# Two-layer hybrid trunk of attention, convolution, RWKV and gated feed-forward

A Trainium2 kernel in raw Bass, and a series of changes to it. Each change is traced through the code, then its result is given.

Each engine runs its own instruction stream, and explicit semaphores order the streams; `LAYERS` is 2, and the `rwkv` part of a layer makes `FT` = 4 trips over `f`, counted by `it`. Weight chunks arrive by DMA in the eight slots of `rawW`, the scalar engine copies each into `hiW`, the vector engine writes the remainder into `loW`, and the tensor engine's matmuls accumulate in eight PSUM banks. In `rwkv` the scalar engine applies sigmoids and exponentials, the vector engine does most elementwise steps, and the pool engine builds `s0bd`, `AC` and `CT` and raises `nrm` and `yy[2]` to a power. The `Steps` counters order vector instructions against each other, and waits with thresholds such as `it + 1` order one engine against another. `phase_end` drains an engine, announces it, and waits for the other engines.

## The inputs

The reference program's inputs, by name, type and shape:

~~~text
x_prompt: float32 [1, 128, 2048]
x_sample: float32 [1, 128, 2048]
cache_k: float32 [1, 2, 128, 2, 128]
cache_v: float32 [1, 2, 128, 2, 128]
state_rwkv: float32 [1, 2, 2, 8, 64, 64]
c: float32 [1, 2048]
c_ctx: float32 [2048]
w_ada: float32 [2, 2048, 12288]
b_ada: float32 [2, 12288]
norm_g: float32 [2, 4, 2048]
w_in: float32 [2, 2048, 4768]
q_norm: float32 [2, 128]
k_norm: float32 [2, 128]
conv_w: float32 [2, 3, 512]
rwkv_mu: float32 [2, 1696]
rwkv_w0: float32 [2, 2, 512]
rwkv_w_up: float32 [2, 2, 32, 512]
rwkv_a0: float32 [2, 2, 512]
rwkv_a_up: float32 [2, 2, 32, 512]
rwkv_g_up: float32 [2, 96, 512]
rwkv_k_k: float32 [2, 512]
rwkv_k_a: float32 [2, 512]
rwkv_r_k: float32 [2, 8, 64]
rwkv_ln_g: float32 [2, 512]
rwkv_ln_b: float32 [2, 512]
w_out: float32 [2, 2048, 2048]
w_gate: float32 [2, 2048, 5632]
w_up: float32 [2, 2048, 5632]
w_down: float32 [2, 5632, 2048]
~~~

## The kernel

This version passes the check below. Parts that the changes do not touch are left out, as marked.

~~~python
from contextlib import ExitStack
import numpy as np
import concourse.bass as bass
from concourse import mybir
F32 = mybir.dt.float32
F32R = mybir.dt.float32r
U32 = mybir.dt.uint32
ALU = mybir.AluOpType
ACT = mybir.ActivationFunctionType
AX = mybir.AxisListType.X
P = 128
LAYERS = 2
D = 2048
KT = D // P
NW = 512
HD = 128
NH, NKV = 8, 2
D_QK = (NH + NKV) * HD
D_ATT = D_QK + NKV * HD
D_CONV = 512
D_RW = 512
RW_HEADS, RH = 8, 64
FT = D_RW // P
OFF_CONV = D_ATT
OFF_RW = OFF_CONV + 3 * D_CONV
RANK, GATE_RANK = 32, 96
D_RWIN = 3 * D_RW + 2 * RANK + GATE_RANK
D_IN = OFF_RW + D_RWIN
D_FF = 5632
EPS, GN_EPS, KK_EPS = 1e-6, 64e-5, 1e-12
ALPHA = float(np.exp(-0.5))
SCALE = float(HD) ** -0.5
HALF = P // 2
LEVELS = 6
CPT = KT // 2
LEAD = 4
SLOTS = 2 * LEAD
WIN_TILES = -(-D_IN // NW)
WIN_LAST = D_IN - (WIN_TILES - 1) * NW
OUT_TILES = D // NW
FF_TILES = D_FF // NW
Q_ADA01 = 0
Q_WIN = Q_ADA01 + 8 * 2
Q_ADA2 = Q_WIN + WIN_TILES * 2
Q_WOUT = Q_ADA2 + 16 * 2
Q_FFN = Q_WOUT + OUT_TILES * 2
Q_LAYER = Q_FFN + FF_TILES * 6
C_ID, C_BO, C_BM, C_LV = 0, 128, 256, 384
C_I2 = C_LV + LEVELS * HALF
C_TRI = C_I2 + HALF
C_COS = C_TRI + 2 * 256
C_SIN = C_COS + P
C_SELT = C_SIN + P
C_ONE = C_SELT + 2
C_HALF = C_ONE + P
C_ALL = C_HALF + 1
COL_MU, COL_W0, COL_A0, COL_KK, COL_KA, COL_RK, COL_LG, COL_LB, COL_CV = 0, 14, 22, 30, 34, 38, 42, 46, 50
ROWS_P = 62
COL_NG = ROWS_P
COL_B = COL_NG + 4 * KT
COLS = COL_B + 6 * KT
VSTEPS, FSTEPS = 74, 25
BARS = 9
def constants():
    c = np.zeros((P, C_ALL), np.float32)
    i = np.arange(P)
    same = lambda b: (i[:, None] // b == i[None, :] // b).astype(np.float32)
    c[:, C_ID:C_ID + P] = np.eye(P)
    c[:, C_BO:C_BO + P] = same(RH)
    c[:, C_BM:C_BM + P] = same(RH) / RH
    for n in range(LEVELS):
        both = same(1 << n) - same(2 << n)
        c[:, C_LV + n * HALF:C_LV + (n + 1) * HALF] = np.concatenate([both[:HALF, :HALF]] * 2)
    c[:, C_I2:C_I2 + HALF] = np.concatenate([np.eye(HALF)] * 2)
    s, t = i[:, None], i[None, :]
    for d, (excl, incl) in enumerate([(s < t, s <= t), (s > t, s >= t)]):
        c[:, C_TRI + d * 256:C_TRI + d * 256 + P] = excl
        c[:, C_TRI + d * 256 + P:C_TRI + (d + 1) * 256] = incl
    half = HD // 2
    inv = (np.float32(1.0) / (np.float32(10000.0) ** (np.arange(0, half, 2, dtype=np.float32) / np.float32(half))))
    ar = (i // 64).astype(np.float32)[:, None] * inv
    ac = (i % 64).astype(np.float32)[:, None] * inv
    ang = np.concatenate([ar, ar, ac, ac], axis=-1).astype(np.float32)
    sign = np.repeat(np.array([-1, 1, -1, 1], np.float32), 32)
    c[:, C_COS:C_COS + P] = np.cos(ang)
    c[:, C_SIN:C_SIN + P] = np.sin(ang) * sign
    for row in range(4):
        c[row, C_SELT + row % 2] = 1
    c[:, C_ONE:C_ONE + P] = 1
    c[:, C_HALF] = -0.5
    return c
def hybrid_trunk(nc, A, O):
    ctx = ExitStack()
    with ctx:
        def sb(name, shape, dt=F32, at=ctx):
            return at.enter_context(nc.sbuf_tensor(name, shape, dt))
        def sem(name):
            return ctx.enter_context(nc.semaphore(name))
# ... lines 99 to 121 left out
        bank = [ctx.enter_context(nc.psum_tensor(f"bank{i}", [P, NW], F32)) for i in range(8)]
# ... lines 123 to 133 left out
        with ExitStack() as ph:
# ... lines 135 to 148 left out
            with ExitStack() as ph2:
                tmp3 = sb("tmp3", [P, 3, 2, P], F32, ph2)
                rkv = sb("rkv", [P, 3, 2, P], F32, ph2)
                kk = sb("kk", [P, 2, P], F32, ph2)
                ksq = sb("ksq", [P, 2, P], F32, ph2)
                nrm = sb("nrm", [P, 2, P], F32, ph2)
                xwa = sb("xwa", [64, 2, P], F32, ph2)
                xg = sb("xg", [GATE_RANK, 2, P], F32, ph2)
# ... lines 157 to 165 left out
                KR = sb("KR", [P, 2, 2, 2, P], F32, ph2)
                be = sb("be", [P, 2, 2, P], F32, ph2)
                ga = sb("ga", [P, 2, 2, P], F32, ph2)
                AE = sb("AE", [P, 2, 4, 256], F32, ph2)
                BF = sb("BF", [P, 2, 4, 256], F32, ph2)
                AC = sb("AC", [P, 2, 4, HALF], F32, ph2)
                X = sb("X", [P, 2, 4, P], F32, ph2)
                CT = sb("CT", [P, 2, 4, HALF], F32, ph2)
                U = sb("U", [P, 2, 4, HALF], F32, ph2)
                rows3 = sb("rows3", [4, NW], F32, ph2)
                Rs = sb("Rs", [P, 4, P], F32, ph2)
                SA = sb("SA", [P, 4, P], F32, ph2)
# ... lines 178 to 193 left out
        aa = [sa_[:, 2 + d].rearrange("p g t -> p (g t)") for d in range(2)]
        yy = sig + aa
        bg0 = kd
        bgt = cs[:].rearrange("p d g t -> p (d g t)")[:, 0:4 * P].rearrange("p (d n j) -> p d n j", d=2, n=2)
# ... lines 198 to 220 left out
        lr_mix, lr_act, ab_z = sem("lr_mix"), sem("lr_act"), sem("ab_z")
        rw_v, rw_sq, rw_nrm, rw_ns, rw_rs = sem("rw_v"), sem("rw_sq"), sem("rw_nrm"), sem("rw_ns"), sem("rw_rs")
        rw_stage, rw_lr, rw_sig, rw_aa = sem("rw_stage"), sem("rw_lr"), sem("rw_sig"), sem("rw_aa")
        rw_s0, rw_VS, rw_Vt, rw_c, rw_E = sem("rw_s0"), sem("rw_VS"), sem("rw_Vt"), sem("rw_c"), sem("rw_E")
# ... lines 225 to 230 left out
        rw_Y, rw_ST, rw_y, rw_mean, rw_yc, rw_y2 = (sem(n) for n in ("rw_Y", "rw_ST", "rw_y", "rw_mean", "rw_yc", "rw_y2"))
        rw_var, rw_vs, rw_vr, rw_o, rw_hi = (sem(n) for n in ("rw_var", "rw_vs", "rw_vr", "rw_o", "rw_hi"))
        ST_v, st_out, y_out = sem("ST_v"), sem("st_out"), sem("y_out")
        ff_s, ff_g, ff_u, ff_T, ff_hi, ff_lo, dn_out = (sem(n) for n in (
            "ff_s", "ff_g", "ff_u", "ff_T", "ff_hi", "ff_lo", "dn_out"))
        ENDS = {"pe": end_pe, "act": end_act, "dve": end_dve, "pool": end_pool}
        AB_BANK = (((4, 5), (6, 0)), ((1, 2), (3, 4)))
        halves = ((slice(0, HALF), slice(HALF, P)), (slice(HALF, P), slice(0, HALF)))
        def settle(eng):
            eng.sem_inc(passed, 1)
        def phase_end(eng, who, l, k):
            settle(eng)
            eng.drain().then_inc(ENDS[who], 1)
            for name, s in ENDS.items():
                if name != who:
                    eng.wait_ge(s, l * BARS + k + 1)
            settle(eng)
        class Steps:
            def __init__(self, eng, s, per):
                self.eng, self.s, self.per, self.n = eng, s, per, 0
            def start(self, it):
                self.base, self.n = it * self.per, 0
            def mark(self, ins):
                ins.then_inc(self.s, 1)
                self.n += 1
            def sync(self):
                self.eng.wait_ge(self.s, self.base + self.n)
            def step(self, ins):
                self.mark(ins)
                self.sync()
            def end(self):
                assert self.n == self.per, (self.n, self.per)
        def col1(c):
            return col[:, c:c + 1]
        def dyn(ap, start, size):
            return ap[:, bass.ds(start, size)]
# ... lines 267 to 274 left out
            def load(q, c, src, width=NW):
                sp.wait_ge(chunk_used, q * 4 + (c + 1))
                sp.dma_start(rawW[:, c % SLOTS, :, 0:width], src).then_inc(raw_full[c % SLOTS], 16)
            def load_tile(q, w, n0, width=NW):
                for c in range(CPT):
                    load(q, c, w[:, 2 * c:2 * c + 2, bass.ds(n0, width)], width)
            def load_down(q, w, j):
                for c in range(2 * OUT_TILES):
                    n0 = (c // 2) * NW
                    load(q, c, w[:, bass.ds(j * 4 + 2 * (c % 2), 2), n0:n0 + NW])
# ... lines 285 to 306 left out
        def _(act):
            def hi(q, c0, c1, width=NW):
                for c in range(c0, c1):
                    act.wait_ge(raw_full[c % SLOTS], q * 8 + 16 * (c // SLOTS + 1))
                    act.wait_ge(chunk_used, q * 4 + (c + 1 + SLOTS - LEAD))
                    act.activation(hiW[:, c % LEAD, :, 0:width], rawW[:, c % SLOTS, :, 0:width],
                                   ACT.Copy).then_inc(hi_ready, 1)
            def tile_done(q):
                act.wait_ge(chunk_used, q * 4 + (CPT + SLOTS))
            def evac(q, out, b, width=NW):
                tile_done(q)
                act.activation(out, bank[b][:, 0:width], ACT.Copy).then_inc(evac_s, 1)
            def ada(q):
                hi(q, 4, 12)
                hi(q + 2, 4, 12)
            def squares(xs, src):
                for g in range(2):
                    act.activation(xs[:, g], src[:, g], ACT.Square, accum_out=ss[:, g:g + 1]).then_inc(sq_in, 1)
            def norm(it, tf):
                for b in range(8):
                    g, kq = b % 2, b // 2
                    act.wait_ge(nt_f, it * 8 + (b + 1))
                    act.activation(actH[:, 4 * kq:4 * kq + 4, g * P:(g + 1) * P],
                                   tf[:, b % 2].rearrange("p (k t) -> p k t", k=4), ACT.Copy).then_inc(nt_hi, 1)
# ... lines 331 to 356 left out
            def conv(l):
                for g in range(2):
                    act.wait_ge(cv_T, l * 6 + (g + 1))
                    act.activation(chT[:, g], bank[4 + g][:].rearrange("p (f t) -> p f t", f=4), ACT.Copy).then_inc(cv_ch, 1)
                for g in range(2):
                    act.wait_ge(cv_out, l * 2 + (g + 1))
                    act.activation(actH[:, 8:12, g * P:(g + 1) * P], cv[:, :, g], ACT.Copy).then_inc(cv_hi, 1)
# ... lines 364 to 397 left out
                               bank[4][0:GATE_RANK, 256:512].rearrange("p (g t) -> p g t", g=2), ACT.Copy)
            def rwkv(l):
                act.wait_ge(lr_mix, l + 1)
                act.activation(xwa[0:32], xwa[0:32], ACT.Tanh)
                act.activation(xg[:], xg[:], ACT.Sigmoid).then_inc(lr_act, 1)
                with act.Fori(0, FT) as f:
                    it = act.snap(l * FT + f)
                    qa = act.snap(l * Q_LAYER + Q_ADA2 + f * 8)
                    act.activation(wS[:], wla[:, :, bass.ds(f * P, P)], ACT.Copy)
                    act.activation(gS[:], wg[:, bass.ds(f * P, P)], ACT.Copy).then_inc(rw_stage, 1)
                    act.wait_ge(rw_lo, it + 1)
                    act.wait_ge(rw_lr, it + 1)
                    for d in range(2):
                        e = act.activation(sig[d], bank[1][:, d * 256:(d + 1) * 256], ACT.Sigmoid,
                                           bias=dyn(col, f + (COL_W0 + 4 * d), 1))
                    e.then_inc(rw_sig, 1)
                    for d in range(2):
                        e = act.activation(aa[d], bank[2][:, d * 256:(d + 1) * 256], ACT.Sigmoid,
                                           bias=dyn(col, f + (COL_A0 + 4 * d), 1))
                    e.then_inc(rw_aa, 1)
                    act.wait_ge(rw_VS, it + 1)
                    act.activation(Vt[:], bank[3][:, 0:256].rearrange("p (g c) -> p g c", g=2), ACT.Copy).then_inc(rw_Vt, 1)
                    act.wait_ge(rw_c, it + 1)
                    for d in range(2):
                        for g in range(2):
                            n = 2 * d + g
                            act.activation(E1[:, d, g], cs[:, d, g], ACT.Exp, bias=amid[:, n:n + 1], scale=-ALPHA)
                            e = act.activation(E2[:, d, g], cs[:, d, g], ACT.Exp, bias=amid[:, 4 + n:5 + n], scale=ALPHA)
                    e.then_inc(rw_E, 1)
                    hi(qa, 4, 8)
                    act.wait_ge(rw_R, it + 1)
                    act.activation(Rs[:], bank[6][:].rearrange("p (n i) -> p n i", n=4), ACT.Copy).then_inc(rw_Rs, 1)
                    hi(qa, 8, 12)
                    def levels(n, q, first=False):
                        for w in range(2):
                            for d in range(2):
                                if w or not first:
                                    act.wait_ge(lv_U, n + (2 * w + d + 3))
                                    act.activation(U[:, d], bank[d][:, 0:4 * HALF].rearrange("p (s t) -> p s t", s=4),
                                                   ACT.Copy).then_inc(lv_Us, 1)
                            hi(q, 4 + 4 * w, 8 + 4 * w)
                            if w == 0 and first:
                                act.wait_ge(rw_bgT, it + 1)
                                act.activation(bgt, bank[7][:].rearrange("p (d n j) -> p d n j", d=2, n=2),
                                               ACT.Copy).then_inc(rw_bgs, 1)
                    levels(it * (2 * LEVELS), qa + 2, first=True)
                    with act.Fori(1, LEVELS // 2) as v:
                        levels(act.snap(it * (2 * LEVELS) + v * 4), act.snap(qa + 2 + v * 2))
                    for half, (done, said) in enumerate(((rw_S1, rw_S1s), (rw_SA, rw_SAs))):
                        act.wait_ge(done, it + 1)
                        for d in range(2):
                            hs = halves[d][half]
                            e = act.activation(SA[hs, 2 * d:2 * d + 2], bank[7][hs, 2 * d * P:(2 * d + 2) * P].rearrange(
                                "p (n i) -> p n i", n=2), ACT.Copy, scale=-1.0)
                        e.then_inc(said, 1)
                    act.wait_ge(rw_ST, it + 1)
                    act.activation(STs[:], bank[1][:, 0:2 * RH].rearrange("p (d j) -> p d j", d=2), ACT.Copy).then_inc(ST_v, 1)
                    act.wait_ge(ST_v, it + 1)
                    for d in range(2):
                        act.dma_start(O["new_rwkv"][0][l][d].rearrange("(f h) i j -> f (h i) j", h=2)[f],
                                      STs[:, d]).then_inc(st_out, 16)
                    act.wait_ge(rw_yc, it + 1)
                    act.activation(yy[1], yy[0], ACT.Square).then_inc(rw_y2, 1)
                    act.wait_ge(rw_o, it + 1)
                    act.activation(actH[:, bass.ds(f + 12, 1), :], yy[0].unsqueeze(1), ACT.Copy).then_inc(rw_hi, 1)
                    act.wait_ge(st_out, it * 32 + 32)
                    settle(act)
            def ffn(l):
                ql = l * Q_LAYER
                def gate(q, j):
                    tile_done(q)
                    for g in range(2):
                        act.activation(sg[:, g], bank[g][:], ACT.Sigmoid).then_inc(ff_s, 1)
                def turned(j):
                    for g in range(2):
                        act.wait_ge(ff_T, l * (2 * FF_TILES) + j * 2 + (g + 1))
                        act.activation(ffH[:, :, g * P:(g + 1) * P],
                                       bank[4 + g][:].rearrange("p (k t) -> p k t", k=4), ACT.Copy).then_inc(ff_hi, 1)
                hi(ql + Q_FFN, 4, 12)
                gate(ql + Q_FFN, 0)
                hi(ql + Q_FFN + 2, 4, 12)
                with act.Fori(1, FF_TILES) as j:
                    qb = act.snap(ql + (Q_FFN - 2) + j * 6)
                    hi(qb, 4, 12)
# ... lines 482 to 547 left out
        def _(pool):
            def power(out, in_):
                n = in_.shape[1]
                return pool.tensor_tensor(out, in_, mhalf.to_broadcast([P, n]), ALU.pow)
            def stats(n, l):
                pool.wait_ge(ms_in, l * 4 + (n + 1))
                power(rstd, ms).then_inc(rs_in, 1)
            pool.wait_ge(con_in, 16)
            pool.memset(s0bd[:], 0.0).then_inc(rw_s0, 1)
            with pool.Fori(0, LAYERS) as l:
                pool.wait_ge(sq_in, l * 8 + 2)
                settle(pool)
                pool.tensor_scalar(ms, ss, 1.0 / D, EPS, ALU.mult, ALU.add).then_inc(ms_in, 1)
                stats(0, l)
                pool.wait_ge(rs_in, l * 4 + 1)
                settle(pool)
                for g in range(2):
                    pool.tensor_scalar(xs1[:, g], x[:, g], rstd[:, g:g + 1], None, ALU.mult).then_inc(xs_in, 1)
# ... lines 566 to 568 left out
                pool.wait_ge(at_ms, l + 1)
                power(qst[:, 104:124], qst[:, 84:104]).then_inc(at_rs, 1)
                phase_end(pool, "pool", l, 2)
                pool.memset(uT[:, :, :, 0:1], 0.0)
                pool.memset(uT[:, :, :, 129:130], 0.0)
                phase_end(pool, "pool", l, 3)
                pool.memset(AE[:], 0.0)
                pool.memset(BF[:], 0.0).then_inc(ab_z, 1)
                pool.wait_ge(ab_z, l + 1)
                settle(pool)
                with pool.Fori(0, FT) as f:
                    it = pool.snap(l * FT + f)
                    for h in range(2):
                        hs = slice(RH * h, RH * h + RH)
                        e = pool.tensor_copy(s0bd[hs, :, hs], s0all[hs, :, bass.ds(f, 1), :].rearrange("p d f j -> p (d f) j"))
                    e.then_inc(rw_s0, 1)
                    pool.wait_ge(rw_s0, it + 2)
                    unit = con[:, C_I2:C_I2 + HALF].unsqueeze(1).broadcast_to([P, 4, HALF])
                    pool.wait_ge(rw_v, it + 1)
                    settle(pool)
                    for d in range(2):
                        pool.tensor_copy(X[:, d, :, 0:HALF], unit)
                    pool.wait_ge(rw_ns, it + 1)
                    power(ksq[:].rearrange("p g t -> p (g t)"), nrm[:].rearrange("p g t -> p (g t)")).then_inc(rw_rs, 1)
                    pool.wait_ge(rw_rs, it + 1)
                    settle(pool)
                    for d in range(2):
                        pool.wait_ge(rw_mA, it * 2 + (d + 1))
                        for k, hs in enumerate(halves[0]):
                            settle(pool)
                            pool.tensor_copy(AC[hs, d], AE[hs, d, :, hs]).then_inc(ac_v, 1)
                            pool.wait_ge(ac_v, it * 4 + (2 * d + k + 1))
                    settle(pool)
                    for d in range(2):
                        pool.tensor_tensor(CT[:, d], AC[:, d],
                                           con[:, C_LV:C_LV + HALF].unsqueeze(1).broadcast_to([P, 4, HALF]),
                                           ALU.mult).then_inc(lv_C, 1)
                    pool.wait_ge(lv_C, it * (2 * LEVELS) + 2)
                    settle(pool)
                    for d in range(2):
                        e = pool.tensor_tensor(X[:, d, :, HALF:P], CT[:, d], unit, ALU.add)
                    e.then_inc(lv_X0, 1)
                    pool.wait_ge(lv_X0, it + 1)
                    settle(pool)
                    with pool.Fori(1, LEVELS) as v:
                        n = pool.snap(it * (2 * LEVELS) + v * 2)
                        for d in range(2):
                            pool.wait_ge(lv_U, n + (d + 1))
                            settle(pool)
                            pool.tensor_tensor(CT[:, d], AC[:, d],
                                               con[:, bass.ds(v * HALF + C_LV, HALF)].unsqueeze(1).broadcast_to([P, 4, HALF]),
                                               ALU.mult).then_inc(lv_C, 1)
                    pool.wait_ge(lv_C, it * (2 * LEVELS) + 2 * LEVELS)
                    pool.wait_ge(rw_vs, it + 1)
                    power(yy[3], yy[2]).then_inc(rw_vr, 1)
                    pool.wait_ge(rw_vr, it + 1)
                    settle(pool)
                phase_end(pool, "pool", l, 4)
                phase_end(pool, "pool", l, 5)
                stats(1, l)
                phase_end(pool, "pool", l, 6)
                pool.memset(o[:], 0.0)
                stats(2, l)
                phase_end(pool, "pool", l, 7)
                stats(3, l)
                phase_end(pool, "pool", l, 8)
        @block.tensor
        def _(pe):
            def mm(out, a, b, start=True, stop=True):
                return pe.matmul(out, a, b, start=start, stop=stop, skip_group_check=True)
            def gemm(q, banks, width=NW, normed=None):
                for c in range(CPT):
                    if normed is not None:
                        pe.wait_ge(nt_lo, normed + 2 * (c // 2) + 2)
                    pe.wait_ge(lo_ready, q * 4 + (c + 1 + LEAD))
                    for n in range(2):
# ... lines 645 to 652 left out
            def free(l, t):
                pe.wait_ge(evac_v, l * (WIN_TILES + OUT_TILES) + (t + 1))
                pe.wait_ge(evac_s, l * (WIN_TILES + OUT_TILES) + (t + 1))
# ... lines 656 to 663 left out
            def turn_rows(rows, b):
                for j in range(4):
                    e = mm(bank[b][:, 2 * j:2 * j + 2], rows[:, j * P:(j + 1) * P], con[0:4, C_SELT:C_SELT + 2])
                return e
            def ada(q, a):
                for t in range(2):
                    pe.wait_ge(rows_out, a + (t + 1))
                    ada_chunks(q + 2 * t, 0, CPT, 2 * t)
                for t in range(2):
                    pe.wait_ge(rows_out, a + (t + 3))
                    turn_rows(rows1[0:4, t], 4 + t).then_inc(ada_post, 1)
            def residual(it, part):
                pe.wait_ge(rg_m, it + 1)
                for g in range(2):
                    for n in range(4):
                        for j in range(4):
                            e = mm(bank[4 * g + n][:, j * P:(j + 1) * P],
                                   modT[:, part, 4 * n + j, g:g + 1].broadcast_to([P, P]), ident)
                        e.then_inc(rg_T, 1)
# ... lines 683 to 692 left out
            def conv(l):
                for which, b0 in ((2, 4), (1, 2), (0, 0)):
                    for g in range(2):
                        for f in range(4):
                            c = OFF_CONV + which * D_CONV + f * P
                            e = pe.transpose(bank[b0 + g][:, f * P:(f + 1) * P], proj[:, g, c:c + P], ident)
                        e.then_inc(cv_T, 1)
            def attention(l, g):
# ... lines 701 to 726 left out
                for v in range(NKV):
                    pe.wait_ge((at_pa, at_pv)[v], it + 1)
                    for k in range(nk // P):
                        V = proj[:, g, D_QK + v * HD:D_QK + (v + 1) * HD] if k == 0 else ctxv[:, v]
                        e = mm(bank[4 + v][:], V, pT[:, k, 4 * v:4 * v + 4].rearrange("p h t -> p (h t)"), k == 0, k == nk // P - 1)
                    e.then_inc(at_O, 1)
            def turn_u(l):
# ... lines 734 to 740 left out
                pe.wait_ge(at_lo, l * 4 + 4)
                settle(pe)
                for g in range(2):
                    c = OFF_RW + 12 * P
# ... lines 745 to 747 left out
            def rwkv(l):
                pe.wait_ge(lr_act, l + 1)
                settle(pe)
                with pe.Fori(0, FT) as f:
                    it = pe.snap(l * FT + f)
# ... lines 753 to 759 left out
                    pe.wait_ge(rw_sq, it + 1)
                    mm(bank[0][:, 0:256], blk1, flat(ksq[:])).then_inc(rw_nrm, 1)
                    pe.wait_ge(rw_v, it + 1)
                    pe.wait_ge(rw_s0, it + 2)
# ... lines 764 to 770 left out
                    for d in range(2):
# ... lines 772 to 775 left out
                        for m, left in enumerate((be, ga)):
                            if d == 1 and m == 1:
                                pe.wait_ge(rw_mA, it * 2 + 1)
                                settle(pe)
                            for g in range(2):
                                for h in range(2):
# ... lines 782 to 796 left out
                    pe.wait_ge(rw_bo, it + 1)
                    mm(bank[3][:, 0:256], blk1, flat(nrm[:])).then_inc(rw_bon, 1)
                    ada_chunks(qa, 6, 8, 7)
                    pe.wait_ge(rw_bv, it + 1)
                    settle(pe)
                    def levels(n, m, q, v, first=False):
                        for w in range(2):
                            for d in range(2):
                                pe.wait_ge(lv_C, n + (2 * w + d + 1))
                                pe.wait_ge(lv_X, n + (2 * w + d + 1))
                                settle(pe)
                                for s in range(4):
                                    for hs in halves[0]:
# ... lines 810 to 813 left out
                            for d in range(2):
                                if w == 0 and first:
                                    continue
                                pe.wait_ge(lv_Us, m + (2 * w + d - 1))
                                settle(pe)
                                for s in range(4):
                                    for hs in halves[0]:
# ... lines 821 to 840 left out
                    for half, (ready, done) in enumerate(((rw_Rs, rw_S1), (rw_R2, rw_SA))):
                        pe.wait_ge(ready, it + 1)
                        settle(pe)
                        for g in range(2):
                            for h in range(2):
# ... lines 846 to 850 left out
                        if half == 0:
                            pe.wait_ge(rr_v, it * 4 + 4)
                            turn_rows(rows3[0:4], 5).then_inc(rp_T, 1)
                            pe.wait_ge(rw_S1s, it + 1)
                            settle(pe)
                            for g in range(2):
                                for h in range(2):
# ... lines 858 to 880 left out
                    pe.wait_ge(rw_y, it + 1)
                    mm(bank[2][:, 0:256], blkm, yy[0]).then_inc(rw_mean, 1)
                    pe.wait_ge(rw_y2, it + 1)
                    mm(bank[2][:, 256:512], blkm, yy[1]).then_inc(rw_var, 1)
            def ffn(l):
                ql = l * Q_LAYER
                def turn(j):
                    pe.wait_ge(ff_u, l * FF_TILES + (j + 1))
                    for g in range(2):
                        for k in range(4):
                            e = pe.transpose(bank[4 + g][:, k * P:(k + 1) * P], ff[:, g, k * P:(k + 1) * P], ident)
                        e.then_inc(ff_T, 1)
# ... lines 893 to 929 left out
            with pe.Fori(0, LAYERS) as l:
# ... lines 931 to 933 left out
                pe.wait_ge(par_rows, l * (13 * 16) + 13 * 16)
                settle(pe)
                for r, n, c in ((0, ROWS_P, 0), (1, 64, COL_NG), (2, 96, COL_B)):
                    e = pe.transpose(bank[1][:, c:c + n], prm[0:n, r], con[0:n, C_ID:C_ID + n])
# ... lines 938 to 972 left out
        def _(dve):
            S = Steps(dve, vsteps, VSTEPS)
            R = Steps(dve, fsteps, FSTEPS)
            TT, TS, STT = dve.tensor_tensor, dve.tensor_scalar, dve.scalar_tensor_tensor
            def lo(q, c0, c1, width=NW):
                for c in range(c0, c1):
                    dve.wait_ge(hi_ready, q * 4 + (c + 1))
                    s = c % SLOTS
                    TT(loW[:, s, :, 0:width], rawW[:, s, :, 0:width], hiW[:, c % LEAD, :, 0:width].bitcast(F32),
                       ALU.subtract).then_inc(lo_ready, 1)
            def tile_done(q):
                dve.wait_ge(chunk_used, q * 4 + (CPT + SLOTS))
            def evac(q, out, b, width=NW):
                tile_done(q)
                dve.tensor_copy(out, bank[b][:, 0:width]).then_inc(evac_v, 1)
# ... lines 988 to 997 left out
            def scaled(it, xs):
                dve.wait_ge(sq_in, it * 4 + 2)
                TS(ms, ss, 1.0 / D, EPS, ALU.mult, ALU.add).then_inc(ms_in, 1)
                dve.wait_ge(rs_in, it * 2 + 1)
                for g in range(2):
                    TS(xs[:, g], x[:, g], rstd[:, g:g + 1], None, ALU.mult).then_inc(xs_in, 1)
            def norm(it, tf, sh, ng):
                bias = lambda p: col[:, COL_B + p * KT:COL_B + (p + 1) * KT].unsqueeze(2).broadcast_to([P, KT, 2])
                S.step(TT(modT[:, sh], modT[:, sh], bias(sh), ALU.add))
                S.step(TT(modT[:, sh + 1], modT[:, sh + 1], bias(sh + 1), ALU.add))
                S.step(TS(modT[:, sh + 1], modT[:, sh + 1], 1.0, None, ALU.add))
                S.step(TT(modT[:, sh + 1], modT[:, sh + 1],
                          col[:, COL_NG + ng * KT:COL_NG + (ng + 1) * KT].unsqueeze(2).broadcast_to([P, KT, 2]), ALU.mult))
                def low(b):
                    g, kq = b % 2, b // 2
                    dve.wait_ge(nt_hi, it * 8 + (b + 1))
                    a = slice(4 * kq, 4 * kq + 4), slice(g * P, (g + 1) * P)
                    TT(actL[:, a[0], a[1]], tf[:, b % 2].rearrange("p (k t) -> p k t", k=4),
                       actH[:, a[0], a[1]].bitcast(F32), ALU.subtract).then_inc(nt_lo, 1)
# ... lines 1017 to 1029 left out
            def residual(it, part, ng):
                cols = lambda c: col[:, c:c + KT].unsqueeze(2).broadcast_to([P, KT, 2])
                S.step(TT(modT[:, part], modT[:, part], cols(COL_B + part * KT), ALU.add))
                TT(modT[:, part], modT[:, part], cols(COL_NG + ng * KT), ALU.mult).then_inc(rg_m, 1)
                dve.wait_ge(sq_in, it * 4 + 4)
# ... lines 1035 to 1072 left out
            def attention(l, g):
# ... lines 1074 to 1077 left out
                if g == 0:
                    dve.wait_ge(at_rs, l + 1)
                S.step(TT(qk[:], raw, per_head(qst[:, 104 + 10 * g:114 + 10 * g], 10, HD), ALU.mult))
                S.mark(TT(qk[:, 0:NH], qk[:, 0:NH], qkw[:, 0:1].broadcast_to([P, NH, HD]), ALU.mult))
                e = TT(qk[:, NH:], qk[:, NH:], qkw[:, 1:2].broadcast_to([P, NKV, HD]), ALU.mult)
                if g == 1:
                    S.step(e)
                    table = lambda c: con[:, c:c + HD].unsqueeze(1).broadcast_to([P, 10, HD])
                    S.mark(TT(qc, qk[:], table(C_COS), ALU.mult))
# ... lines 1087 to 1101 left out
                dve.wait_ge(at_P, it + 1)
                S.step(dve.reciprocal(qst[:, 56:64], qst[:, 48:56]))
                TT(pr[:, :, 0:nk], pr[:, :, 0:nk], per_head(qst[:, 56:64], NH, nk), ALU.mult).then_inc(at_Pn, 1)
                dve.wait_ge(at_PT, it * 2 + 2)
# ... lines 1106 to 1113 left out
            def turn_u(l):
                for b in range(3):
                    dve.wait_ge(u_T, l * 7 + (b + 4))
                    dve.tensor_copy(uT[:, 4 * b:4 * b + 4, 1, 1:129], bank[(3, 6, 7)[b]][:].rearrange("p (f t) -> p f t", f=4))
            def rwkv(l):
# ... lines 1119 to 1128 left out
                dve.wait_ge(lr_mix, l + 1)
                settle(dve)
                flat = lambda t: t.rearrange("p g t -> p (g t)")
                with dve.Fori(0, FT) as f:
# ... lines 1133 to 1147 left out
                    r_, k_, v_ = (rkv[:, n] for n in range(3))
                    R.step(TS(kk[:], k_, dyn(col, f + COL_KK, 1), None, ALU.mult))
                    TT(ksq[:], kk[:], kk[:], ALU.mult).then_inc(rw_sq, 1)
                    R.mark(dve.memset(cs[:, :, :, 0:1], 0.0))
                    dve.wait_ge(rw_sig, it + 1)
                    for d in range(2):
                        for g in range(2):
                            R.mark(dve.tensor_tensor_scan(cs[:, d, g, 1:129], ones, sig[d][:, g * P:(g + 1) * P], 0.0,
                                                          ALU.mult, ALU.add))
                    dve.wait_ge(rw_nrm, it + 1)
                    TS(flat(nrm[:]), bank[0][:, 0:256], KK_EPS, None, ALU.add).then_inc(rw_ns, 1)
                    R.sync()
                    mid = cs[:, :, :, 64:65].rearrange("p d g o -> p d (g o)")
                    TS(amid[:, 0:4].rearrange("p (d g) -> p d g", d=2), mid, ALPHA, None, ALU.mult)
                    TS(amid[:, 4:8].rearrange("p (d g) -> p d g", d=2), mid, -ALPHA, None, ALU.mult).then_inc(rw_c, 1)
                    dve.wait_ge(rw_aa, it + 1)
                    for d in range(2):
                        R.mark(TS(flat(kd[:, d]), aa[d], dyn(col, f + COL_KA, 1), dyn(oka, f, 1), ALU.mult, ALU.add))
                    R.mark(dve.tensor_copy(flat(gT[:]), bank[6][:, 0:256]))
                    R.sync()
                    for d in range(2):
                        R.mark(TT(kd[:, d], kd[:, d], k_, ALU.mult))
                    dve.wait_ge(rw_rs, it + 1)
                    R.step(TT(kk[:], kk[:], ksq[:], ALU.mult))
                    for d in range(2):
                        R.mark(TT(flat(be[:, d]), flat(kk[:]), aa[d], ALU.mult))
                    R.sync()
                    dve.wait_ge(rw_E, it + 1)
                    for d in range(2):
                        Ei, Ex, Ev = ((E1[:, d, :, 1:129], E1[:, d, :, 0:128], E2[:, d, :, 1:129]) if d == 0 else
                                      (E2[:, d, :, 0:128], E2[:, d, :, 1:129], E1[:, d, :, 0:128]))
                        TT(KR[:, d, :, 0], kk[:], Ex, ALU.mult)
                        TT(KR[:, d, :, 1], r_, Ei, ALU.mult)
                        TT(ga[:, d], kd[:, d], Ev, ALU.mult)
                        TT(be[:, d], be[:, d], Ev, ALU.mult).then_inc(rw_kr, 1)
                    dve.wait_ge(rw_Vt, it + 1)
                    for d, mid in ((0, E2[:, 0, 1, 0:1]), (1, E1[:, 1, 1, 128:129])):
                        e = TS(S0s[:, d], bank[3][:, 256 + d * P:256 + (d + 1) * P], mid, None, ALU.mult)
                    e.then_inc(rw_S0s, 1)
                    lo(qa, 4, 6)
                    for d in range(2):
                        dve.wait_ge(rw_A, it * 2 + (d + 1))
                        if d == 0:
                            dve.wait_ge(ab_z, l + 1)
                        mask = con[:, C_TRI + d * 256:C_TRI + (d + 1) * 256].bitcast(U32).unsqueeze(1).broadcast_to([P, 2, 256])
                        settle(dve)
                        for m, (dst, done) in enumerate(((AE, rw_mA), (BF, rw_m))):
                            for h in range(2):
                                e = dve.copy_predicated(dst[:, d, h:4:2], mask,
                                                        bank[AB_BANK[d][m][h]][:].rearrange("p (g t) -> p g t", g=2))
                            e.then_inc(done, 1)
                    R.mark(TT(nrm[:], kd[:, 0], kd[:, 1], ALU.add))
                    R.step(TS(ksq[:], r_, dyn(col, f + COL_RK, 1), None, ALU.mult))
                    TT(nrm[:], nrm[:], ksq[:], ALU.mult).then_inc(rw_bo, 1)
                    for d, end in ((0, E1[:, 0, 0, 128:129]), (1, E2[:, 1, 0, 0:1])):
                        TS(bg0[:, d, 0], be[:, d, 0], end, None, ALU.mult)
# ... lines 1204 to 1206 left out
                    dve.wait_ge(rw_bon, it + 1)
                    TT(flat(nrm[:]), bank[3][:, 0:256], flat(v_), ALU.mult).then_inc(rw_bv, 1)
                    tile_done(qa)
                    dve.tensor_copy(rows3[0:4], bank[7][0:4, :]).then_inc(rr_v, 1)
# ... lines 1211 to 1230 left out
                        levels(dve.snap(it * (2 * LEVELS) + v * 4), dve.snap(it * (2 * LEVELS - 2) + v * 4),
                               dve.snap(qa + 2 + v * 2), v)
                    dve.wait_ge(rw_W2, it + 1)
                    for d in range(2):
                        two = halves[d][1]
                        e = TT(Rs[two, 2 * d:2 * d + 2], Rs[two, 2 * d:2 * d + 2],
                               bank[6][two, 2 * d * P:(2 * d + 2) * P].rearrange("p (n i) -> p n i", n=2), ALU.add)
                    e.then_inc(rw_R2, 1)
                    dve.wait_ge(rp_T, it * 4 + 4)
                    dve.tensor_copy(mod[:, bass.ds(f * 32 + 88, 8)], bank[5][:, 0:8])
                    y0, y1, y2, y3 = yy
                    dve.wait_ge(rw_Y, it + 1)
                    dve.tensor_copy(y0, bank[0][:, 0:256]).then_inc(rw_y, 1)
                    dve.wait_ge(rw_y, it + 1)
                    dve.wait_ge(rw_mean, it + 1)
                    TT(y0, y0, bank[2][:, 0:256], ALU.subtract).then_inc(rw_yc, 1)
                    dve.wait_ge(rw_yc, it + 1)
                    dve.wait_ge(rw_var, it + 1)
                    TS(y2, bank[2][:, 256:512], GN_EPS, None, ALU.add).then_inc(rw_vs, 1)
                    dve.wait_ge(rw_vr, it + 1)
                    R.step(TT(y0, y0, y3, ALU.mult))
                    R.step(TS(y0, y0, dyn(col, f + COL_LG, 1), dyn(col, f + COL_LB, 1), ALU.mult, ALU.add))
                    R.step(TT(y0, y0, flat(nrm[:]), ALU.add))
                    TT(y0, y0, flat(gT[:]), ALU.mult).then_inc(rw_o, 1)
                    dve.wait_ge(rw_hi, it + 1)
                    TT(actL[:, bass.ds(f + 12, 1)], y0.unsqueeze(1), actH[:, bass.ds(f + 12, 1)].bitcast(F32),
                       ALU.subtract).then_inc(rw_lo, 1)
                    R.end()
            def ffn(l):
                ql = l * Q_LAYER
                def gate(q):
                    tile_done(q)
                    for g in range(2):
                        dve.wait_ge(ff_s, gate.base + (g + 1))
                        e = TT(sg[:, g], sg[:, g], bank[g][:], ALU.mult)
                    e.then_inc(ff_g, 1)
                def up(q, j):
                    tile_done(q)
                    dve.wait_ge(ff_g, l * FF_TILES + (j + 1))
                    for g in range(2):
                        e = TT(ff[:, g], sg[:, g], bank[2 + g][:], ALU.mult)
                    e.then_inc(ff_u, 1)
                def turned(j):
                    for g in range(2):
                        dve.wait_ge(ff_hi, l * (2 * FF_TILES) + (j * 2 + (g + 1)))
                        TT(ffL[:, :, g * P:(g + 1) * P], bank[4 + g][:].rearrange("p (k t) -> p k t", k=4),
                           ffH[:, :, g * P:(g + 1) * P].bitcast(F32), ALU.subtract).then_inc(ff_lo, 1)
                def down(q, n):
                    dve.wait_ge(chunk_used, q * 4 + (2 * n + 2 + SLOTS))
                    for g in range(2):
                        out = o[:, g, n * NW:(n + 1) * NW]
                        e = TT(out, out, bank[(6 if n % 2 == 0 else 4) + g][:], ALU.add)
                    e.then_inc(dn_out, 1)
                def down_all(q, last=False):
                    for n in range(4):
                        if n < 2 or not last:
                            lo(q, 4 + 2 * n, 6 + 2 * n)
                        down(q, n)
# ... lines 1289 to 1320 left out
            with dve.Fori(0, LAYERS) as l:
# ... lines 1322 to 1327 left out
                dve.wait_ge(cols_T, l + 1)
                S.step(dve.tensor_copy(col[:], bank[1][:, 0:COLS]))
                S.mark(TS(muh[:], col[:, COL_MU:COL_MU + 14], 0.5, None, ALU.mult))
                S.mark(TS(omu[:], col[:, COL_MU:COL_MU + 14], -1.0, 1.0, ALU.mult, ALU.add))
                S.step(TS(oka[:], col[:, COL_KA:COL_KA + 4], -1.0, 1.0, ALU.mult, ALU.add))
                phase_end(dve, "dve", l, 0)
                norm(l * 2, tf1, 0, 0)
# ... lines 1335 to 1375 left out
INS = ["x_prompt", "x_sample", "cache_k", "cache_v", "state_rwkv", "c", "c_ctx", "w_ada", "b_ada", "norm_g", "w_in",
       "q_norm", "k_norm", "conv_w", "rwkv_mu", "rwkv_w0", "rwkv_w_up", "rwkv_a0", "rwkv_a_up", "rwkv_g_up",
       "rwkv_k_k", "rwkv_k_a", "rwkv_r_k", "rwkv_ln_g", "rwkv_ln_b", "w_out", "w_gate", "w_up", "w_down"]
OUTS = {"y_prompt": (1, P, D), "y_sample": (1, P, D), "new_k": (1, LAYERS, P, NKV, HD), "new_v": (1, LAYERS, P, NKV, HD),
        "new_rwkv": (1, LAYERS, 2, RW_HEADS, RH, RH)}
def build(nc, shapes):
    A = {n: nc.dram_tensor(f"in_{n}", shapes[n], F32, kind="ExternalInput").ap() for n in INS + ["consts"]}
    O = {n: nc.dram_tensor(f"out_{n}", s, F32, kind="ExternalOutput").ap() for n, s in OUTS.items()}
    hybrid_trunk(nc, A, O)
# ... lines 1385 to 1394 left out
~~~

## The check

Each version is built for the chip and then run in the instruction-level simulator with its race detector on. The run must end, and the outputs must be finite and agree with the reference within bounds. A version can fail by a data race (a PSUM bank conflict among them), a semaphore race, a deadlock, NaN or inf, wrong values, a read of memory that it has not written, or a refusal by the build. The simulator fills memory that was never written with NaN and refuses most reads of bytes that still belong to an earlier tile.

## Change 1, to the kernel above

~~~diff
--- before.py
+++ after.py
@@ -590,8 +590,6 @@
                         pool.tensor_copy(X[:, d, :, 0:HALF], unit)
                     pool.wait_ge(rw_ns, it + 1)
                     power(ksq[:].rearrange("p g t -> p (g t)"), nrm[:].rearrange("p g t -> p (g t)")).then_inc(rw_rs, 1)
-                    pool.wait_ge(rw_rs, it + 1)
-                    settle(pool)
                     for d in range(2):
                         pool.wait_ge(rw_mA, it * 2 + (d + 1))
                         for k, hs in enumerate(halves[0]):
~~~

The change removes the pool engine's own wait on `rw_rs`, and the `settle(pool)` after it, following the `power` call that writes `ksq`. Two things are to be checked: whether every later access to `ksq` and every later write to `nrm` is ordered behind that `power`, and whether the `AC` copies that follow on the pool engine are independent of its result.

`power` raises `rw_rs` once per trip, so `dve.wait_ge(rw_rs, it + 1)` passes only when that trip's `power` is complete. Behind this wait the vector engine runs `R.step(TT(kk[:], kk[:], ksq[:], ALU.mult))`, and later both `R.mark(TT(nrm[:], kd[:, 0], kd[:, 1], ALU.add))`, which rewrites `nrm`, and the `COL_RK` step that rewrites `ksq`. The next `TT(ksq[:], kk[:], kk[:], ALU.mult)` comes a trip later in the same FIFO, and the tensor engine reads its result behind `rw_sq`. These accesses stay ordered.

The `AC` copies read `AE` and write `AC`, while `power` touches `ksq`, `nrm` and a constant. The Trainium skill's GPSIMD page says that consecutive Pool instructions are no barrier between Q7 cores. Each `d` starts with `pool.wait_ge(rw_mA, it * 2 + (d + 1))`. The vector engine raises `rw_mA` twice per trip, on `copy_predicated` into `AE`, and issues both after its own `rw_rs` wait. Passing `rw_mA` therefore already means that `power` has completed, and a `settle(pool)` still precedes every copy.

Verdict: it passes the check.

Result: the version passed the check.

## Change 2, to the kernel above

~~~diff
--- before.py
+++ after.py
@@ -415,6 +415,8 @@
                         e = act.activation(aa[d], bank[2][:, d * 256:(d + 1) * 256], ACT.Sigmoid,
                                            bias=dyn(col, f + (COL_A0 + 4 * d), 1))
                     e.then_inc(rw_aa, 1)
+                    act.wait_ge(rw_ns, it + 1)
+                    act.activation(ksq[:], nrm[:], ACT.Sqrt).then_inc(rw_rs, 1)
                     act.wait_ge(rw_VS, it + 1)
                     act.activation(Vt[:], bank[3][:, 0:256].rearrange("p (g c) -> p g c", g=2), ACT.Copy).then_inc(rw_Vt, 1)
                     act.wait_ge(rw_c, it + 1)
~~~

The change adds to the scalar engine's `rwkv` a wait on `rw_ns` and a `Sqrt` activation from `nrm` into `ksq` that increments `rw_rs`. Two things are to be checked: whether the increments of `rw_rs` per iteration match the waits for `it + 1`, and whether all writes to `ksq` are ordered and leave the factor that the multiply into `kk` expects.

The new `Sqrt` raises `rw_rs` by one per trip, and the pool engine's `power` into `ksq` still raises it by one. That makes two against `pool.wait_ge(rw_rs, it + 1)` and `dve.wait_ge(rw_rs, it + 1)`. In trip 0 either writer alone releases both waits. The total of 2 then meets trip 1's threshold before that trip writes anything.

Both writers start from `rw_ns` at `it + 1`, raised once by the vector engine, and each writes the whole of `ksq`. The pool engine waits on `rw_rs` only after issuing its own `power`, and the scalar engine does not wait on it before `Sqrt`. The two streams are independent, so two writes to `ksq` have no order: a data race.

The contents differ too: `power` uses `mhalf`, the -0.5 of `c[:, C_HALF] = -0.5`, and the multiply into `kk` needs that inverse root, while `Sqrt` leaves the root itself. On the vector engine the count and the factor take effect at that multiply, behind the `amid`, `kd` and `gT` steps. The writes stand directly behind `rw_ns`, so their race is met first.

Verdict: it fails with a data race.

Result: the version failed with a data race.

~~~text
RaceCondition: Single-core race (core 0)
WRITE(ksq) without proper synchronization with prior op WRITE(ksq) which is Activation instruction #239, but this WRITE is only synchronized with Activation instructions through #236.
Prior Instruction I-1630 : ACT Activation wait:S[rw_ns]>=R[Activation_tmp_1597] out=[dt.float32@ksq_set:[[256, 128], [1, 256]]] in=[dt.float32@nrm_set:[[256, 128], [1, 256]], 0, 1, 0] func=ActivationFunctionType.Sqrt  update:S[rw_rs]++1
Current Instruction I-2599 :  PL TensorTensor wait:S[rw_ns]>=R[Pool_tmp_2592] out=[dt.float32@ksq_set:[[256, 128], [1, 256]]] in=[dt.float32@nrm_set:[[256, 128], [1, 256]], dt.float32@con_set+1730:[[1731, 128], [0, 256]]] op=AluOpType.pow  update:S[rw_rs]++1
~~~

## Change 3, on top of change 1

~~~diff
--- before.py
+++ after.py
@@ -619,7 +619,6 @@
                     pool.wait_ge(lv_C, it * (2 * LEVELS) + 2 * LEVELS)
                     pool.wait_ge(rw_vs, it + 1)
                     power(yy[3], yy[2]).then_inc(rw_vr, 1)
-                    pool.wait_ge(rw_vr, it + 1)
                     settle(pool)
                 phase_end(pool, "pool", l, 4)
                 phase_end(pool, "pool", l, 5)
~~~

The change removes the pool engine's own wait on `rw_vr` after the `power` call that ends its `rwkv` loop body, and keeps `settle(pool)`. Two things are to be checked: whether every later access to `yy[3]` and every later write to `yy[2]` is ordered behind that `power`, and whether the pool engine's next iteration and `phase_end` are correct without that wait.

`yy[2]` and `yy[3]` are the two `aa` buffers. `dve.wait_ge(rw_vr, it + 1)` precedes the multiply of `y0` by `y3`, and `power` raises `rw_vr` once per trip. The scalar engine's next sigmoids into `aa` follow `act.wait_ge(rw_o, it + 1)`, raised by the vector engine after that multiply. These accesses are ordered, and `phase_end` drains the engine before signalling.

Within the loop, `power` is now followed only by `settle(pool)`, a semaphore increment that waits for nothing, and then by the next trip's two copies into `s0bd`. The Trainium skill's GPSIMD page says that a Q7 core serves its 16 partitions of an instruction and goes on to the next while other cores still work. `power` spans 128 partitions, so core 4 reads rows 64–79 of `yy[2]`.

The copy for `h` = 0 keeps rows 0–63 on the same cores. The copy for `h` = 1 starts at partition 64, and with the shares counted from an instruction's first partition its first 16 rows fall to core 0. Core 0 can read rows 64–79 of `s0all` while core 4 is still reading those partitions for `power`. The tensors differ, but with no wait between the two instructions two cores can use the same 16 partitions at the same time, which the check counts as a data race.

Verdict: it fails with a data race.

Result: the version failed with a data race.

~~~text
RaceCondition: Serialization hazard (Pool instruction with Q7 core 4 reading SBUF partitions 64-79 then Pool instruction with Q7 core 0 reading SBUF partitions 64-79): the earlier instruction is Pool instruction #40 and engine Pool is only synchronized with Pool instructions through #39 when the current instruction issues; two Q7 cores both reading, or both writing, the same 16 SBUF partitions at the same time can corrupt data and hang the Pool engine (seen on trn2 hardware). Make the Pool engine wait for the earlier instruction's completion before it issues the current one.
Earlier instruction:
[cut]
~~~
